# A change to a kernel

A Trainium2 kernel in raw Bass. Each change is traced through the code before it is run; then its result is given, and at the end why.

## The inputs

From the reference program:

~~~python
D_MODEL = 1024
BATCH = 1
SEQ = 128
DEPTH = 2
DEC_BATCH = 1
DEC_SEQ = 256
PAST_LEN = 128
GRID_W = 64
N_HEADS = 8
N_KV_HEADS = 2
HEAD_DIM = 64
GQA_GROUP = N_HEADS // N_KV_HEADS
AXIS_ROPE_DIM = HEAD_DIM // 2
ROPE_THETA = 10000.0
Q_BLOCK = 128
ATT_Q = N_HEADS * HEAD_DIM
ATT_KV = N_KV_HEADS * HEAD_DIM
CONV_CH = 512
CONV_K = 31
FOURIER_GROUPS = 4
FOURIER_GROUP_CH = 128
FOURIER_CH = FOURIER_GROUPS * FOURIER_GROUP_CH
SGU_GROUPS = 4
SGU_GROUP_CH = 128
SGU_CH = SGU_GROUPS * SGU_GROUP_CH
CHUNK = 128
FFN_DIM = 2816
N_SUBLAYERS = 3
N_MOD = 3 * N_SUBLAYERS
EVEN_IN = ATT_Q + 2 * ATT_KV + 2 * CONV_CH
EVEN_OUT = ATT_Q + CONV_CH
ODD_IN = FOURIER_CH + 2 * SGU_CH
ODD_OUT = FOURIER_CH + SGU_CH
N_EVEN = (DEPTH + 1) // 2
N_ODD = DEPTH // 2
RMS_EPS = 1e-6
LN_EPS = 1e-5
kernel_name = 'hybrid_diffusion_prefix_trunk_step'
_drawn_inputs = setup_inputs
def setup_inputs(seed: int = 0) -> dict:
    key = jax.random.key(seed)
    ks = jax.random.split(key, 25)
    def nrm(k, shape, s):
        return jax.random.normal(k, shape, jnp.float32) * s
    return {
        'x_prompt': nrm(ks[0], (BATCH, SEQ, D_MODEL), 1.0),
        'x_sample': nrm(ks[1], (DEC_BATCH, DEC_SEQ, D_MODEL), 1.0),
        'cache_k': nrm(ks[2], (DEC_BATCH, N_EVEN, PAST_LEN, N_KV_HEADS, HEAD_DIM), 1.0),
        'cache_v': nrm(ks[3], (DEC_BATCH, N_EVEN, PAST_LEN, N_KV_HEADS, HEAD_DIM), 1.0),
        'c': nrm(ks[4], (DEC_BATCH, D_MODEL), 1.0),
        'c_ctx': nrm(ks[5], (D_MODEL,), 1.0),
        'w_mod': nrm(ks[6], (DEPTH, D_MODEL, N_MOD * D_MODEL), 0.3 * D_MODEL ** -0.5),
        'b_mod': nrm(ks[7], (DEPTH, N_MOD * D_MODEL), 0.01),
        'norm_g': 1.0 + nrm(ks[8], (DEPTH, N_SUBLAYERS, D_MODEL), 0.05),
        'ffn_w_in': nrm(ks[9], (DEPTH, 2, D_MODEL, 2 * FFN_DIM), D_MODEL ** -0.5),
        'ffn_w_out': nrm(ks[10], (DEPTH, 2, FFN_DIM, D_MODEL), FFN_DIM ** -0.5),
        'ev_w_in': nrm(ks[11], (N_EVEN, D_MODEL, EVEN_IN), D_MODEL ** -0.5),
        'ev_w_out': nrm(ks[12], (N_EVEN, EVEN_OUT, D_MODEL), EVEN_OUT ** -0.5),
        'q_norm_g': 1.0 + nrm(ks[13], (N_EVEN, HEAD_DIM), 0.05),
        'k_norm_g': 1.0 + nrm(ks[14], (N_EVEN, HEAD_DIM), 0.05),
        'conv_w': nrm(ks[15], (N_EVEN, CONV_K, CONV_CH), CONV_K ** -0.5),
        'conv_b': nrm(ks[16], (N_EVEN, CONV_CH), 0.01),
        'conv_norm_g': 1.0 + nrm(ks[17], (N_EVEN, CONV_CH), 0.05),
        'conv_norm_b': nrm(ks[18], (N_EVEN, CONV_CH), 0.01),
        'od_w_in': nrm(ks[19], (N_ODD, D_MODEL, ODD_IN), D_MODEL ** -0.5),
        'od_w_out': nrm(ks[20], (N_ODD, ODD_OUT, D_MODEL), ODD_OUT ** -0.5),
        'sgu_norm_g': 1.0 + nrm(ks[21], (N_ODD, SGU_CH), 0.05),
        'sgu_norm_b': nrm(ks[22], (N_ODD, SGU_CH), 0.01),
        'sgu_w': nrm(ks[23], (N_ODD, SGU_GROUPS, CHUNK, CHUNK), CHUNK ** -0.5),
        'sgu_b': 1.0 + nrm(ks[24], (N_ODD, SGU_GROUPS, CHUNK), 0.01),
    }
def setup_inputs(seed=0):
    import zlib
    import numpy as np
    out = dict(_drawn_inputs(seed))
    spreads = {}
    factors = {'cache_k': 8.0,
     'cache_v': 8.0,
     'b_mod': 3.836,
     'q_norm_g': 8.0,
     'conv_b': 8.0,
     'conv_norm_g': 8.0,
     'conv_norm_b': 8.0,
     'sgu_norm_g': 8.0,
     'sgu_norm_b': 8.0,
     'sgu_b': 8.0}
    for name, (base, spread) in spreads.items():
        noise = np.random.default_rng([zlib.crc32(name.encode()), seed]).standard_normal(out[name].shape)
        drawn = base * np.exp(spread * noise) if base else spread * noise
        out[name] = __import__('jax').numpy.asarray(drawn.astype(out[name].dtype))
    for name, factor in factors.items():
        out[name] = (out[name] * factor).astype(out[name].dtype)
    return out
~~~

## The kernel

This version passes the check below. Parts that the changes do not touch are left out, as marked.

~~~python
from contextlib import ExitStack
import numpy as np
import concourse.bass as bass
import concourse.mybir as mybir
FP32 = mybir.dt.float32
F32R = mybir.dt.float32r
ALU = mybir.AluOpType
ACT = mybir.ActivationFunctionType
AX = mybir.AxisListType
P = 128
D_MODEL, CTX, LAT, PAST = 1024, 128, 256, 128
TOK = CTX + LAT
TT = TOK // P
SEGS = [(0, 0, CTX), (1, CTX, TOK)]
KT = D_MODEL // P
FFN = 2816
FT = FFN // P
HEADS, KV_HEADS, HD = 8, 2, 64
# ... lines 19 to 30 left out
RMS_EPS, LN_EPS = 1e-6, 1e-5
# ... lines 32 to 40 left out
FFN_OUT_UNITS = FT // 2
FFN_UNITS = FT + FFN_OUT_UNITS
# ... lines 43 to 63 left out
B_BMOD, B_CONV_B = 0, MODT
B_CN_G, B_CN_B, B_SN_G, B_SN_B = (B_CONV_B + CT * i for i in range(1, 5))
# ... lines 66 to 69 left out
def shape_constants():
    ident = np.eye(P, dtype=np.float32)
    swap = ident.reshape(P // 2, 2, P)[:, ::-1].reshape(P, P)
# ... lines 73 to 87 left out
    return (ident, np.ascontiguousarray(rope, dtype=np.float32), np.ascontiguousarray(fourier, dtype=np.float32))
# ... lines 89 to 115 left out
def modulation_pairs(w_mod):
    w = w_mod[0, :, 0:2 * D_MODEL].reshape(KT, P, 2, KT, P).transpose(3, 1, 0, 2, 4)
# ... lines 118 to 120 left out
def modulation_rows(w_mod):
    w = w_mod.transpose(0, 2, 1).reshape(2 * MODT, P, D_MODEL)[FIRST_TILES:]
    return np.ascontiguousarray(w, dtype=np.float32)
def build(nc, cache_k, cache_v, c, c_ctx, sgu_w, sgu_b, k_ident, k_rope, k_fourier, w_units, w_pairs, w_rows,
          x_cols, cond_cols, cols_a, cols_b, conv_cols, y_cols, new_cache_k, new_cache_v):
    ctx = ExitStack()
    with ctx:
        def sb(name, shape, dt=FP32, stack=ctx):
            return stack.enter_context(nc.sbuf_tensor(name, shape, dt))
        def sem(name):
            return ctx.enter_context(nc.semaphore(name))
# ... lines 132 to 135 left out
        w_hi = sb("w_hi", [P, RING, UNIT], F32R)
        m_raw = sb("m_raw", [P, MRING, UNIT])
        x = sb("x", [P, KT, TOK])
        a_hi = sb("a_hi", [P, KT, TOK], F32R)
        a_lo = sb("a_lo", [P, KT, TOK], F32R)
# ... lines 141 to 146 stand in the diff
        cond = sb("cond", [P, KT, COND_ROWS])
        cond_raw = sb("cond_raw", [P, 2 * KT])
        mod_pick = sb("mod_pick", [P, 2])
        mod_part = sb("mod_part", [P, 2, PAIR])
        scale_bias = sb("scale_bias", [P, KT])
# ... lines 152 to 155 left out
        stat = sb("stat", [P, 32])
        stat_row = sb("stat_row", [P, 32])
        warm = sb("warm", [P, 16])
        glu = sb("glu", [P, 1, TOK])
        r = ExitStack()
        h_hi = sb("h_hi", [P, FT, TOK], F32R, r)
        h_lo = sb("h_lo", [P, FT, TOK], F32R, r)
# ... lines 163 to 169 stand in the diff
        r.close()
        r = ExitStack()
        e_diag = sb("e_diag", [P, TT, P], stack=r)
        taps_buf = sb("taps_buf", [P, TAP_BUFS, CONV_N], stack=r)
        padded = sb("padded", [P, CT, PAD_N], stack=r)
# ... lines 175 to 207 left out
        ps = ctx.enter_context(nc.psum_tensor("ps", [P, 8, 512], FP32))
        raw_in = [sem(f"raw_in{i}") for i in range(RING)]
        hi_done = sem("hi_done")
        lo_done = sem("lo_done")
        unit_done = sem("unit_done")
        pair_in = [sem(f"pair_in{k}") for k in range(KT)]
        mod_used = sem("mod_used")
        tile_in = [sem(f"tile_in{i}") for i in range(TRING)]
        half_used, tile_used = sem("half_used"), sem("tile_used")
        rows_in, silu_rows = sem("rows_in"), sem("silu_rows")
        part_copied = sem("part_copied")
        cols_done = sem("cols_done")
        first_mods = sem("first_mods")
        first_sums = sem("first_sums")
        const_in, cond_in = sem("const_in"), sem("cond_in")
        x_in = [sem(f"x_in{h}") for h in range(2)]
        vectors_in = sem("vectors_in")
        setup = sem("setup")
        pick_ready = sem("pick_ready")
# ... lines 227 to 234 stand in the diff
        silu_done, h_hi_done = sem("silu_done"), sem("h_hi_done")
        prod_done, h_ready = sem("prod_done"), sem("h_ready")
        out_done = sem("out_done")
        e_in, e_zero, sig_done, glu_done, conv_done = (
            sem(n) for n in ("e_in", "e_zero", "sig_done", "glu_done", "conv_done"))
        qk_copied, qk_sq_done, qk_stat, qk_ms, qk_root, qk_wide_done, qk_bc, qk_normed = (
            sem(n) for n in ("qk_copied", "qk_sq_done", "qk_stat", "qk_ms", "qk_root", "qk_wide_done",
                             "qk_bc", "qk_normed"))
        swap_done, roped, e_t, e_tc, kdup_done, cache_out = (
            sem(n) for n in ("swap_done", "roped", "e_t", "e_tc", "kdup_done", "cache_out"))
        score_done, max_done, exp_done, prob_done, pt_done, pt_copied, pv_done = (
            sem(n) for n in ("score_done", "max_done", "exp_done", "prob_done", "pt_done", "pt_copied", "pv_done"))
        mix_hi, mix_ready = sem("mix_hi"), sem("mix_ready")
        tap_ready, tap_added = sem("tap_ready"), sem("tap_added")
        ln_mean_done, ln_xc, ln_sq, ln_stat, ln_ms, ln_root, ln_diag, ln_bc, ln_y = (
            sem(n) for n in ("ln_mean_done", "ln_xc", "ln_sq", "ln_stat", "ln_ms", "ln_root",
                             "ln_diag", "ln_bc", "ln_y"))
        ln_out = sem("ln_out")
        conv_summed, v_summed = sem("conv_summed"), sem("v_summed")
        ln_added = sem("ln_added")
        o_in, o_copied, o_t, o_tc, o_z_done, o_z_copied, o_sgu, o_bias, o_four = (
            sem(n) for n in ("o_in", "o_copied", "o_t", "o_tc", "o_z_done", "o_z_copied", "o_sgu", "o_bias",
# ... lines 257 to 264 left out
        def mod_rows(b):
            return m_raw[:, b // 2, b % 2 * D_MODEL:(b % 2 + 1) * D_MODEL]
        def cond_row(cnd):
            return mod_rows(TRING + cnd)
# ... lines 269 to 273 left out
        def _(sp):
            def load_unit(u, i=0):
                sp.wait_ge(unit_done, u + 1 + RING * i)
                sp.dma_start(w_raw[:, slot(u), :].unsqueeze(1),
# ... lines 278 to 280 left out
            def load_tile(n, i=0):
                sp.wait_ge(tile_used, n + 1 + sum(STEP_TILES) * i)
                sp.dma_start(mod_rows(n % TRING).unsqueeze(1),
                             w_rows[bass.ds(n + sum(STEP_TILES) * i, 1)].rearrange("t p n -> p t n")
                             ).then_inc(tile_in[n % TRING], 16)
            def load_ffn(s):
                u0, n = UNIT0[s], TILE0[s]
                if s == 0:
                    load_unit(u0)
                    load_pair(0)
                    load_pair(1)
                    load_unit(u0 + 1)
                    for k in range(2, KT):
                        load_pair(k)
                    load_unit(u0 + 2)
# ... lines 296 to 298 left out
                    for cnd, src in enumerate((c_ctx.unsqueeze(0), c)):
                        sp.dma_start(cond_row(cnd), src.to_broadcast([P, D_MODEL])).then_inc(rows_in, 16)
                else:
                    load_unit(u0)
                    load_unit(u0 + 1)
                    load_unit(u0 + 2)
# ... lines 305 to 308 left out
                for rounds, with_tiles in ((TILE_LOOPS[s], True), (LOOPS - TILE_LOOPS[s], False)):
                    if rounds:
                        with sp.Fori(0, rounds) as i:
                            for b in range(RING):
                                load_unit(u0 + 3 + RING * done + b, i)
# ... lines 314 to 318 left out
                for j, tiles in enumerate(TILES_OUT[s]):
                    load_unit(u0 + FT + 1 + j)
# ... lines 321 to 324 left out
            sp.dma_start(ident[:], k_ident).then_inc(const_in, 16)
# ... lines 326 to 343 left out
            for j in range(M1_UNITS):
                load_unit(u + j)
                if j == 3:
# ... lines 347 to 350 left out
                    for g in range(CT):
                        sp.dma_start(bs[:, g, :], sgu_b[0, g:g + 1, :].to_broadcast([P, P])).then_inc(o_in, 16)
            load_ffn(5)
            for d in range(KT):
                sp.wait_ge(x_ready, KT * N_SUB + d + 1)
                sp.dma_start(y_cols[:, d, :], x[:, d, :]).then_inc(out_done, 16)
            sp.wait_ge(out_done, 16 * KT)
            sp.wait_ge(cache_out, 32)
        @block.gpsimd
        def _(pool):
# ... lines 361 to 366 stand in the diff
                    if n > 1 or d > 1:
                        pool.wait_ge(acc_done, (ADDED - 1) * (n - 1) + d - 1)
                    first = n_sq[:, 0, :] if d == 1 else n_acc[:]
                    nc.gpsimd.tensor_tensor(n_acc[:], first, n_sq[:, d, :], ALU.add).then_inc(acc_done, 1)
# ... lines 371 to 379 left out
            for m, j in enumerate(POOL_TILES):
                acc = conv[:, j, :]
                for k in range(1, CONV_K):
# ... lines 383 to 386 left out
                    nc.gpsimd.tensor_tensor(acc, acc, taps_buf[:, n % TAP_BUFS, :], ALU.add).then_inc(tap_added, 1)
            pool.wait_ge(tap_added, len(POOL_TILES) * (CONV_K - 1))
            def add_channel_squares(m, sq):
                for j in range(1, CT):
# ... lines 391 to 393 left out
                    nc.gpsimd.tensor_tensor(sq[:, 0, :], sq[:, 0, :], sq[:, j, :], ALU.add).then_inc(ln_added, 1)
# ... lines 395 to 398 left out
            pool.wait_ge(acc_done, (ADDED - 1) * 4)
            for j in range(1, CT):
# ... lines 401 to 403 left out
                nc.gpsimd.tensor_tensor(o_vn[:, 0, 0:TOK], o_v[:, 0, :] if j == 1 else o_vn[:, 0, 0:TOK], o_v[:, j, :],
                                        ALU.add).then_inc(v_summed, 1)
            pool.wait_ge(v_summed, CT - 1)
            add_channel_squares(1, o_sq)
            pool.wait_ge(ln_added, 2 * (CT - 1))
# ... lines 409 to 415 stand in the diff
                nc.scalar.activation(cond[:, :, i:i + 1], cond_raw[:, i * KT:(i + 1) * KT].unsqueeze(2),
                                     ACT.Silu).then_inc(cond_ready, 1)
            def split(u, i=0):
                act.wait_ge(raw_in[slot(u)], 16 * (u // RING + 1) + 16 * i)
                act.wait_ge(unit_done, u + 1 + RING * i)
                nc.scalar.activation(w_hi[:, slot(u), :], w_raw[:, slot(u), :], ACT.Copy).then_inc(hi_done, 1)
            def preload(n, func):
                nc.scalar.activation(warm[:, n:n + 1], ones[:, 0:1], func)
# ... lines 424 to 433 stand in the diff
                        act.wait_ge(full_done, 2 * (KT * n + d) + cnd + 1)
                        nc.scalar.activation(a_hi[:, d, lo:hi], n_full[:, d, lo:hi], ACT.Identity,
                                             bias=m_shift[:, n, d, cnd:cnd + 1]).then_inc(a_hi_done, 1)
            def ffn(s):
                u0, f = UNIT0[s], FFN_AT[s]
                def step(t, b, i):
                    if u0 + t:
                        split(u0 + t + 2, i)
                    act.wait_ge(unit_done, RING + u0 + t + 1 + RING * i)
# ... lines 443 to 452 left out
                split(u0 + FT + 2)
                ahead = min(FFN_UNITS - FT - 2, UNITS - (u0 + FT + 3))
                with act.Fori(0, ahead // RING) as i:
                    for b in range(RING):
                        split(u0 + FT + 3 + b, i)
                for b in range(ahead // RING * RING, ahead):
                    split(u0 + FT + 3 + b)
                if s < 5:
                    split(u0 + FFN_UNITS + 1)
            norm_stats(0)
# ... lines 463 to 468 left out
            for cnd in range(2):
                nc.scalar.activation(cond_row(cnd), cond_row(cnd), ACT.Silu).then_inc(silu_rows, 1)
            ffn(0)
            norm_stats(1)
# ... lines 473 to 479 left out
            def tap_products(m, k0, k1):
                j = POOL_TILES[m]
                for k in range(k0, k1):
                    w = conv_wt[:, j, k:k + 1]
                    src = padded[:, j, k:k + CONV_N]
                    if k == 0:
                        act.wait_ge(glu_done, j + 1)
                        nc.scalar.activation(conv[:, j, :], src, ACT.Identity, scale=w,
                                             bias=vec_b[:, B_CONV_B + j:B_CONV_B + j + 1]).then_inc(tap_ready, 1)
# ... lines 489 to 492 left out
                    nc.scalar.activation(taps_buf[:, n % TAP_BUFS, :], src, ACT.Copy, scale=w).then_inc(tap_ready, 1)
# ... lines 494 to 498 left out
            for n in range(2, 5):
# ... lines 500 to 502 left out
                for h in range(2):
# ... lines 504 to 507 left out
                    if tile is not None:
                        act.wait_ge(qk_copied, m + 1)
                        nc.scalar.activation(qk_sq[:, tile, :], dst, ACT.Square).then_inc(qk_sq_done, 1)
# ... lines 511 to 518 left out
            nc.scalar.activation(stat_row[:, 0:30], stat[:, 0:30], ACT.Sqrt).then_inc(qk_root, 1)
# ... lines 520 to 534 left out
            for m in range(PAIR_STEPS + 1):
                if m < PAIR_STEPS:
# ... lines 537 to 542 left out
                    for h in range(2):
                        n = 2 * m + h
                        ins = nc.scalar.activation(probs(m)[:, h, 0:width], ps[:, SCORE_BANK[m % 2] + h, 0:width], ACT.Exp,
                                                   bias=smaxn[:, n:n + 1], scale=HD ** -0.5, accum_out=ssum[:, n:n + 1])
# ... lines 547 to 567 left out
            def layer_norm_root(m, src):
                for j in range(CT):
                    act.wait_ge(ln_xc, CT * m + j + 1)
                    nc.scalar.activation(qk_sq[:, j, :] if m == 0 else o_sq[:, j, :], src[:, j, :],
                                         ACT.Square).then_inc(ln_sq, 1)
                act.wait_ge(ln_ms, m + 1)
                nc.scalar.activation(stat_row[:, 0:TT], stat[:, 0:TT], ACT.Sqrt).then_inc(ln_root, 1)
# ... lines 575 to 577 left out
            for j in range(CT):
                act.wait_ge(ln_y, j + 1)
                nc.scalar.activation(qk[:, j, :], qk_sq[:, j, :], ACT.Silu, bias=vec_b[:, B_CN_B + j:B_CN_B + j + 1],
                                     scale=vec_b[:, B_CN_G + j:B_CN_G + j + 1]).then_inc(ln_out, 1)
# ... lines 582 to 595 left out
            for j in range(6):
# ... lines 597 to 602 left out
                if j == 2:
                    for k in range(CT):
                        act.wait_ge(ln_xc, CT + k + 1)
                        nc.scalar.activation(o_sq[:, k, :], o_v[:, k, :], ACT.Square).then_inc(ln_sq, 1)
                if j == 4:
                    act.wait_ge(ln_ms, 2)
                    nc.scalar.activation(stat_row[:, 0:TT], stat[:, 0:TT], ACT.Sqrt).then_inc(ln_root, 1)
            for j in range(CT):
                act.wait_ge(ln_y, CT + j + 1)
                nc.scalar.activation(o_v[:, j, :], o_sq[:, j, :], ACT.Identity, bias=vec_b[:, B_SN_B + j:B_SN_B + j + 1],
                                     scale=vec_b[:, B_SN_G + j:B_SN_G + j + 1]).then_inc(ln_out, 1)
# ... lines 614 to 619 left out
            for tt in range(TT):
                act.wait_ge(o_t, tt + 2)
                nc.scalar.activation(o_vn[:, tt, :], ps[:, O_VBANK[tt], :], ACT.Copy).then_inc(o_tc, 1)
            split(u + 8)
            for g in range(CT):
                act.wait_ge(o_four, g + 1)
                for _, lo, hi in SEGS:
                    nc.scalar.activation(a_hi[:, g, lo:hi], ps[:, 4 + g, lo:hi], ACT.Copy,
                                         scale=float((hi - lo) * P) ** -0.5).then_inc(mix_hi, 1)
# ... lines 629 to 634 left out
            norm_stats(5)
# ... lines 636 to 638 left out
        def _(dve):
            self_n = [0]
            def mark(ins):
                ins.then_inc(dve_self, 1)
                self_n[0] += 1
                return self_n[0]
            def split(u, i=0):
                dve.wait_ge(hi_done, u + 1 + RING * i)
                nc.vector.tensor_tensor(w_lo[:, slot(u), :], w_raw[:, slot(u), :], w_hi[:, slot(u), :].bitcast(FP32),
                                        ALU.subtract).then_inc(lo_done, 1)
# ... lines 649 to 653 left out
            def first_modulation(k):
                dve.wait_ge(cols_done, k + 1)
                nc.vector.tensor_scalar(m_shift[:, 0, k, :], ps[:, 7, 0:2], vec_a[:, A_BMOD + k:A_BMOD + k + 1], None, ALU.add)
                nc.vector.tensor_scalar(m_scale[:, 0, k, :], ps[:, 7, 2:4], scale_bias[:, k:k + 1],
                                        vec_a[:, A_NORM_G + k:A_NORM_G + k + 1], ALU.add, ALU.mult).then_inc(first_mods, 1)
            def mod_tile(n, i=0):
# ... lines 660 to 663 left out
                for cnd, out, done in ((0, row_products(), half_used), (1, mod_rows(n % TRING), tile_used)):
                    nc.vector.scalar_tensor_tensor(
                        out, mod_rows(n % TRING), 1.0, cond_row(cnd), ALU.mult, ALU.mult,
                        accum_out=mod_cols[:, bass.ds(FIRST_TILES + n + step * i, 1), cnd]).then_inc(done, 1)
            def mod_ready(tiles):
                dve.wait_ge(tile_used, TRING + tiles - FIRST_TILES)
            def bias(s, which):
                layer, m = s // 3, 3 * (s % 3) + which
                v, base = (vec_a, A_BMOD) if layer == 0 else (vec_b, B_BMOD)
                return v[:, base + m * KT:base + (m + 1) * KT].unsqueeze(2).to_broadcast([P, KT, 2])
# ... lines 674 to 676 left out
            def modulation_in(s):
                mod_ready((3 * s + 2) * KT)
                mark(nc.vector.tensor_tensor(m_shift[:, s], raw_mod(s, 0), bias(s, 0), ALU.add))
                dve.wait_ge(dve_self, mark(nc.vector.tensor_tensor(m_scale[:, s], raw_mod(s, 1), bias(s, 1), ALU.add)))
                g = vec_a[:, A_NORM_G + s * KT:A_NORM_G + (s + 1) * KT].unsqueeze(2).to_broadcast([P, KT, 2])
                dve.wait_ge(dve_self, mark(nc.vector.scalar_tensor_tensor(
                    m_scale[:, s], m_scale[:, s], 1.0, g, ALU.add, ALU.mult)))
            def modulation_gate(s):
                mod_ready(3 * (s + 1) * KT)
                n = mark(nc.vector.tensor_tensor(m_gate[:, s], raw_mod(s, 2), bias(s, 2), ALU.add))
                dve.wait_ge(dve_self, n)
                if s % 3 != 1:
                    dve.wait_ge(dve_self, mark(nc.vector.tensor_scalar(m_gate[:, s], m_gate[:, s], 0.5, None, ALU.mult)))
            def residual(s, d):
# ... lines 691 to 708 stand in the diff
                for cnd, lo, hi in SEGS:
                    dve.wait_ge(a_hi_done, 2 * (KT * n + d) + cnd + 1)
                    ins = nc.vector.scalar_tensor_tensor(a_lo[:, d, lo:hi], n_full[:, d, lo:hi],
                                                         m_shift[:, n, d, cnd:cnd + 1],
# ... lines 713 to 723 stand in the diff
                def step(t, b, i, tiles):
                    if u0 + t:
                        split(u0 + t + 2, i)
                    dve.wait_ge(silu_done, FT * f + t + 1 + RING * i)
                    nc.vector.tensor_tensor(glu[:, 0, :], glu[:, 0, :], ps[:, 2 * b + 1, 0:TOK],
                                            ALU.mult).then_inc(prod_done, 1)
# ... lines 730 to 748 left out
                n += sum(STEP_TILES) * TILE_LOOPS[s]
                for j, tiles in enumerate(TILES_OUT[s]):
                    if u0 + FT + 2 + j < UNITS:
                        split(u0 + FT + 2 + j)
                    for _ in range(tiles):
# ... lines 754 to 763 stand in the diff
                    else:
                        dve.wait_ge(unit_done, RING + u0 + FFN_UNITS)
                    residual(s, d)
            dve.sem_inc(lo_done, RING)
            dve.sem_inc(tile_used, TRING)
# ... lines 769 to 771 left out
            nc.vector.tensor_reduce(mod_pick[:], ident[:].rearrange("p (a b) -> p b a", a=4)[:, 0:2, :], axis=AX.X,
                                    op=ALU.add).then_inc(pick_ready, 1)
            for h in range(2):
                dve.wait_ge(x_in[h], 16)
                dve.sem_inc(x_ready, KT // 2)
            dve.wait_ge(vectors_in, 16)
            dve.wait_ge(dve_self, mark(nc.vector.tensor_scalar(
                scale_bias[:], vec_a[:, A_BMOD + KT:A_BMOD + 2 * KT], 1.0, None, ALU.add)))
            for d in range(1, KT):
                dve.wait_ge(sq_done, d + 1)
                if d > 1:
# ... lines 783 to 794 stand in the diff
            first_modulation(1)
            dve.wait_ge(first_mods, 2)
            scaled(0, 1)
            low(0, 1)
            part_copy(2)
            split(1)
            first_modulation(2)
            for k in range(2, KT):
                dve.wait_ge(first_mods, k + 1)
                scaled(0, k)
                if k + 1 < KT:
                    part_copy(k + 1)
                low(0, k)
                if k + 1 < KT:
                    first_modulation(k + 1)
# ... lines 810 to 816 stand in the diff
            def taps(j, k0, k1):
                for k in range(k0, k1):
                    if k == 0:
                        ins = nc.vector.tensor_scalar(conv[:, j, :], padded[:, j, 0:CONV_N], conv_wt[:, j, 0:1],
                                                      vec_b[:, B_CONV_B + j:B_CONV_B + j + 1], ALU.mult, ALU.add)
                    else:
                        dve.wait_ge(dve_self, tap_at[j])
                        ins = nc.vector.scalar_tensor_tensor(conv[:, j, :], padded[:, j, k:k + CONV_N],
                                                             conv_wt[:, j, k:k + 1], conv[:, j, :], ALU.mult, ALU.add)
                    if k < CONV_K - 1:
                        tap_at[j] = mark(ins)
                    else:
                        ins.then_inc(conv_done, 1)
            def glu_mul(j):
                dve.wait_ge(sig_done, j + 1)
                dve.wait_ge(e_zero, 1)
                for sgm, lo, hi in SEGS:
                    ins = nc.vector.tensor_tensor(padded[:, j, PAD_AT[sgm]:PAD_AT[sgm] + hi - lo],
                                                  e_sig[:, j % 2, lo:hi], ps[:, GLU_BANK[j], lo:hi], ALU.mult)
# ... lines 836 to 850 left out
            nc.vector.tensor_scalar(stat[:, 0:NS], ps[:, 6, 0:NS], 1.0 / HD, RMS_EPS, ALU.mult, ALU.add).then_inc(qk_ms, 1)
            dve.wait_ge(qk_root, 1)
            dve.wait_ge(dve_self, mark(nc.vector.reciprocal(stat_row[:, 0:NS], stat_row[:, 0:NS])))
            nc.vector.tensor_copy(qk_wide[:], stat_row[:, 0:NS].unsqueeze(2).to_broadcast([P, NS, HD])).then_inc(qk_wide_done, 1)
# ... lines 855 to 857 left out
            for j in range(QT + 1):
                dve.wait_ge(qk_bc, j + 1)
                col = B_QG if j < QT else B_KG
                nc.vector.scalar_tensor_tensor(qk[:, j, :], qk[:, j, :], vec_b[:, col:col + 1], ps[:, BC_BANKS[j], 0:TOK],
                                               ALU.mult, ALU.mult).then_inc(qk_normed, 1)
            dve.wait_ge(e_in, 48)
            dve.wait_ge(qk_normed, QT + 1)
            a = mark(nc.vector.tensor_tensor(rot[:], qk[:, :, CTX:], rope[:, R_COS:R_COS + LAT].unsqueeze(1)
                                             .to_broadcast([P, QT + 1, LAT]), ALU.mult))
            dve.wait_ge(dve_self, a)
            dve.wait_ge(swap_done, 1)
            for lo, hi, bank in SWAP_BANKS:
                n = hi - lo
                a = mark(nc.vector.tensor_tensor(qk[:, lo:hi, CTX:], ps[:, bank, 0:n * LAT].rearrange("p (c b) -> p c b", c=n),
                                                 rope[:, R_SIN:R_SIN + LAT].unsqueeze(1).to_broadcast([P, n, LAT]), ALU.mult))
            dve.wait_ge(dve_self, a)
            nc.vector.tensor_tensor(qk[:, :, CTX:], qk[:, :, CTX:], rot[:], ALU.add).then_inc(roped, 1)
# ... lines 875 to 878 left out
            def attention(m):
                width = CTX if m % TT == 0 else LAT + PAST
# ... lines 881 to 883 left out
                a = mark(nc.vector.tensor_reduce(smax[:, at], ps[:, bank:bank + 2, 0:width], axis=AX.X, op=ALU.max))
                dve.wait_ge(dve_self, a)
                nc.vector.tensor_scalar(smaxn[:, at], smax[:, at], -(HD ** -0.5), None, ALU.mult).then_inc(max_done, 1)
            def normalize(m):
                width = CTX if m % TT == 0 else LAT + PAST
                dve.wait_ge(exp_done, m + 1)
                dve.wait_ge(dve_self, mark(nc.vector.reciprocal(srec[:, 2 * m:2 * m + 2], ssum[:, 2 * m:2 * m + 2])))
                for h in range(2):
                    buf = probs(m)[:, h, 0:width]
                    ins = nc.vector.tensor_scalar(buf, buf, srec[:, 2 * m + h:2 * m + h + 1], None, ALU.mult)
# ... lines 894 to 915 left out
            dve.wait_ge(dve_self, mark(nc.vector.tensor_tensor(conv_sum(), conv[:, 0, :], conv[:, 1, :], ALU.add)))
            dve.wait_ge(dve_self, mark(nc.vector.tensor_tensor(conv_sum(), conv_sum(), conv[:, 2, :], ALU.add)))
            dve.wait_ge(tap_added, len(POOL_TILES) * (CONV_K - 1))
            nc.vector.tensor_tensor(conv_sum(), conv_sum(), conv[:, 3, :], ALU.add).then_inc(conv_summed, 1)
            def layer_norm(m, src, dst, sq, at):
                dve.wait_ge(ln_mean_done, m + 1)
                for j in range(CT):
                    for sgm, lo, hi in SEGS:
                        ins = nc.vector.tensor_tensor(dst[:, j, lo:hi], src[:, j, at[sgm]:at[sgm] + hi - lo],
                                                      ps[:, 4, lo:hi], ALU.subtract)
                    ins.then_inc(ln_xc, 1)
            def layer_norm_scale(m, bank, diag):
                dve.wait_ge(ln_stat, m + 1)
                nc.vector.tensor_scalar(stat[:, 0:TT], ps[:, bank, 0:TT], 1.0 / CONV_CH, LN_EPS, ALU.mult, ALU.add).then_inc(ln_ms, 1)
                dve.wait_ge(ln_root, m + 1)
                dve.wait_ge(dve_self, mark(nc.vector.reciprocal(stat[:, 8:8 + TT], stat_row[:, 0:TT])))
                for tt in range(TT):
                    ins = nc.vector.tensor_scalar(diag[:, tt, :], ident[:], stat[:, 8 + tt:9 + tt], None, ALU.mult)
# ... lines 934 to 941 left out
            for j in range(CT):
                nc.vector.tensor_tensor(qk_sq[:, j, :].rearrange("p (a b) -> p a b", a=TT),
                                        qk[:, j, :].rearrange("p (a b) -> p a b", a=TT),
                                        ps[:, 4:4 + TT, TOK:], ALU.mult).then_inc(ln_y, 1)
# ... lines 946 to 949 left out
            modulation_in(2)
            for d in range(KT):
                if d % 4 < 3:
                    dve.wait_ge(y_done, (KT - 1) + (d // 4) * 3 + d % 4 + 1)
# ... lines 954 to 966 stand in the diff
            split(u + 3)
            split(u + 4)
            layer_norm(1, o_v, o_v, o_sq, [0, CTX])
            split(u + 5)
# ... lines 971 to 974 left out
            for j in range(CT):
                nc.vector.tensor_tensor(o_sq[:, j, :], o_v[:, j, :], ps[:, 4, 0:TOK], ALU.mult).then_inc(ln_y, 1)
            split(u + 8)
            for g in range(CT):
                dve.wait_ge(mix_hi, 2 * QT + 2 * g + 2)
                for _, lo, hi in SEGS:
                    ins = nc.vector.scalar_tensor_tensor(a_lo[:, g, lo:hi], ps[:, 4 + g, lo:hi], float((hi - lo) * P) ** -0.5,
                                                         a_hi[:, g, lo:hi].bitcast(FP32), ALU.mult, ALU.subtract)
# ... lines 983 to 985 left out
            for g in range(CT):
                dve.wait_ge(o_sgu, g + 1)
                a = mark(nc.vector.tensor_tensor(o_sq[:, g, :].rearrange("p (a b) -> p a b", a=TT),
                                                 ps[:, g, 0:TOK].rearrange("p (a b) -> p a b", a=TT),
                                                 bs[:, g:g + 1, :].to_broadcast([P, TT, P]), ALU.add))
                dve.wait_ge(dve_self, a)
                dve.wait_ge(o_copied, 12)
                nc.vector.tensor_tensor(o_sq[:, g, :], o_sq[:, g, :], o_u[:, g, :], ALU.mult).then_inc(o_bias, 1)
# ... lines 994 to 1001 left out
            modulation_in(5)
            for d in range(KT):
                if d % 4 < 3:
                    dve.wait_ge(y_done, 3 * (KT - 1) + 6 + (d // 4) * 3 + d % 4 + 1)
# ... lines 1006 to 1012 stand in the diff
        def _(pe):
            mm = nc.tensor.matmul
            def three(out, whi, wlo, mhi, mlo, start, stop):
                mm(out, whi, mhi, start=start, stop=False)
                mm(out, whi, mlo, start=False, stop=False)
                return mm(out, wlo, mhi, start=False, stop=stop)
# ... lines 1019 to 1049 left out
            def mod_sums(k):
# ... lines 1051 to 1053 left out
                for t in range(KT):
                    j = t % 4
                    ins = mm(ps[32 * j:32 * j + 32, SUM_BANK[k % 2], 0:PAIR], cond[:, t, :],
                             first_pair(k)[:, t * PAIR:(t + 1) * PAIR], start=t < 4, stop=t >= 4)
                ins.then_inc(mod_used, 1)
            def mod_columns(k):
# ... lines 1060 to 1062 left out
                for q in range(PAIR_TILES):
                    ins = mm(ps[:, 7, 2 * q:2 * q + 2], mod_part[:, k % 2, q * P:(q + 1) * P], mod_pick[:], start=True, stop=True)
                ins.then_inc(cols_done, 1)
            def token_sums(out, src, k, last):
                for tt in range(TT):
                    ins = mm(out[:, tt:tt + 1], src[:, tt * P:(tt + 1) * P], ones[:, 0:1], start=(k == 0 and tt == 0),
                             stop=last, skip_group_check=True)
                return ins
            def spread(bank, diag):
                for tt in range(TT):
# ... lines 1073 to 1087 stand in the diff
            def norm(n):
                norm_sums(n)
                keep_busy(BUSY_SUMS)
                norm_spread(n)
                keep_busy(BUSY_SPREAD)
            def ffn(s):
                u0, f = UNIT0[s], FFN_AT[s]
                def step(t, i):
                    pe.wait_ge(prod_done, FT * f + t + 1 + RING * i)
                    in_unit(u0 + t, 2 * (t % RING), i)
                if s:
                    first_units(u0, (0, 2), s)
# ... lines 1100 to 1114 left out
                out_unit(u0 + FT, 0, 0, True)
                pe.wait_ge(h_ready, 1 + FT * (f + 1))
                rounds = (FFN_OUT_UNITS - 2) // RING
                with pe.Fori(0, rounds) as i:
                    for b in range(RING):
                        out_unit(u0 + FT + 1 + b, 1 + b, i)
                for t in range(1 + RING * rounds, FFN_OUT_UNITS - 1):
                    out_unit(u0 + FT + t, t, 0)
                u = u0 + FFN_UNITS - 1
# ... lines 1124 to 1130 left out
            def proj_out(u, kt0, d0, last, ready, beside=None):
# ... lines 1132 to 1138 left out
                                    a_hi[:, kt0 + k, :], a_lo[:, kt0 + k, :], not last and k == 0, last and k == 3)
                    if last:
                        ins.then_inc(y_done if d < 3 else unit_done, 1)
                    if d == 2 and beside is not None:
                        beside()
# ... lines 1144 to 1150 stand in the diff
            token_sums(ps[:, 0, :], n_acc[:], 0, True).then_inc(stat_done, 1)
            keep_busy(BUSY_SUMS)
            norm_spread(0)
            pe.wait_ge(cond_ready, 2)
            mod_sums(0)
# ... lines 1156 to 1183 left out
            def qk_sums(j):
                pe.wait_ge(qk_sq_done, (j + 1) % (QT + 1) + 1)
                for tt in range(TT):
                    n = 2 * (TT * j + tt)
                    ins = mm(ps[:, 6, n:n + 2], qk_sq[:, j, tt * P:(tt + 1) * P], pick_half[:], start=True, stop=True)
# ... lines 1189 to 1197 left out
            nc.tensor.transpose(ps[:, 2, 0:P], ck_nat[:], ident[:])
            for tt in range(TT):
                ins = nc.tensor.transpose(ps[:, 3, tt * P:(tt + 1) * P], v_raw[:, tt * P:(tt + 1) * P], ident[:])
# ... lines 1201 to 1207 left out
            for j in range(QT + 1):
                for tt in range(TT):
                    n = 2 * (TT * j + tt)
                    ins = mm(ps[:, BC_BANKS[j], tt * P:(tt + 1) * P], qk_wide[:, n:n + 2, :].rearrange("p a b -> p (a b)"),
                             ident[:], start=True, stop=True)
                ins.then_inc(qk_bc, 1)
            pe.wait_ge(qk_normed, 3)
            for lo, hi, bank in SWAP_BANKS:
                for j in range(lo, hi):
                    pe.wait_ge(qk_normed, j + 1)
                    ins = mm(ps[:, bank, (j - lo) * LAT:(j - lo + 1) * LAT], rope[:, R_SWAP:R_SWAP + P], qk[:, j, CTX:],
                             start=True, stop=True)
            ins.then_inc(swap_done, 1)
            nc.tensor.transpose(ps[:, 3, 0:P], qk[:, QT, 0:CTX], ident[:]).then_inc(e_t, 1)
# ... lines 1222 to 1226 left out
            def scores(m):
                j, tt = m // TT, m % TT
# ... lines 1229 to 1246 left out
            def values(m):
                j, tt = m // TT, m % TT
# ... lines 1249 to 1271 left out
            def variances(m, sq, bank):
                pe.wait_ge(ln_added, (CT - 1) * (m + 1))
                token_sums(ps[:, bank, :], sq[:, 0, :], 0, True).then_inc(ln_stat, 1)
# ... lines 1275 to 1297 left out
            means(o_vn[:, 0, 0:TOK], [0, CTX])
# ... lines 1299 to 1304 left out
            spread(4, o_diag).then_inc(ln_bc, 1)
            pe.wait_ge(o_in, 16 * (2 + CT))
            for n in range(2 * TT):
                tt, h = n // 2, n % 2
# ... lines 1309 to 1312 left out
                for gg in range(2):
                    ins = mm(ps[:, O_ZBANK[n], gg * 2 * P:(gg + 1) * 2 * P], o_f[:, 2 * h + gg, tt * P:(tt + 1) * P],
# ... lines 1315 to 1317 left out
            for g in range(CT):
                ins = nc.tensor.transpose(ps[:, 6, g * P:(g + 1) * P], ws_nat[:, g, :], ident[:])
# ... lines 1320 to 1322 left out
            for tt in range(TT):
                for j in range(CT):
                    ins = nc.tensor.transpose(ps[:, O_VBANK[tt], j * P:(j + 1) * P], o_v[:, j, tt * P:(tt + 1) * P], ident[:])
# ... lines 1326 to 1328 left out
            for g in range(CT):
                for cs in range(2):
                    z = slice(g * 2 * P + cs * P, g * 2 * P + (cs + 1) * P)
                    mm(ps[:, 4 + g, 0:CTX], o_z[:, 0, z], fourier[:, F_CTX + cs * P:F_CTX + (cs + 1) * P],
                       start=cs == 0, stop=cs == 1)
                for cs in range(2):
                    z = slice(g * 2 * P + cs * P, g * 2 * P + (cs + 1) * P)
                    for lt in range(2):
                        at = F_LAT + (2 * lt + cs) * LAT
                        ins = mm(ps[:, 4 + g, CTX:TOK], o_z[:, 1 + lt, z], fourier[:, at:at + LAT],
# ... lines 1339 to 1341 left out
            for g in range(CT):
                for tt in range(TT):
                    ins = mm(ps[:, g, tt * P:(tt + 1) * P], o_vn[:, tt, g * P:(g + 1) * P], ws_t[:, g, :], start=True, stop=True)
# ... lines 1345 to 1352 left out
FFN_AT = {0: 0, 2: 1, 3: 2, 5: 3}
M_Y = {0: 0, 2: 6, 3: 6, 5: 12}
O_BANK = [0, 2, 6, 0, 2, 6]
O_ZBANK = [0, 1, 2, 3, 5, 0]
O_VBANK = [7, 1, 2]
GLU_BANK = [0, 6, 4, 6]
QKV_BANK = {2: 2, 3: 4, 4: 0}
BC_BANKS = [0, 1, 2, 3, 7]
# ... lines 1361 to 1371 stand in the diff
_OUTS = [(P, KT, TOK), (1, 1, CTX, KV_HEADS, HD), (1, 1, CTX, KV_HEADS, HD)]
def kernel(**inputs):
    import concourse.bacc as bacc
    from concourse.bass_utils import run_bass_kernel_spmd
    nc = bacc.Bacc("TRN2", target_bir_lowering=False, num_devices=1, dynamic_dma_scratch_size=2048)
# ... lines 1377 to 1398 left out
    y = np.ascontiguousarray(y.transpose(2, 1, 0)).reshape(1, TOK, D_MODEL)
    return y[:, :CTX], y[:, CTX:], new_cache_k, new_cache_v
~~~

## The check

Each version is built for the chip and then run in the instruction-level simulator with its race detector on. The run must end, and the outputs must be finite and agree with the reference within bounds. A version can fail by a data race, a semaphore race, a deadlock, NaN or inf, wrong values, a read of memory that it has not written, or a refusal by the build. The simulator fills memory that was never written with NaN and refuses most reads of bytes that still belong to an earlier tile.

## Change 1, to the kernel above

~~~diff
--- before.py
+++ after.py
@@ -141,6 +141,7 @@
         ident = sb("ident", [P, P])
         ones = sb("ones", [P, P])
         ones_mean = sb("ones_mean", [P, P])
+        eps = sb("eps", [P, 1])
         vec_a = sb("vec_a", [P, A_ROWS])
         vec_b = sb("vec_b", [P, B_ROWS])
         conv_wt = sb("conv_wt", [P, CT, CONV_K])
@@ -163,7 +164,6 @@
         r.close()
         r = ExitStack()
         n_sq = sb("n_sq", [P, KT, TOK], stack=r)
-        n_diag = sb("n_diag", [P, TT, P], stack=r)
         n_acc = sb("n_acc", [P, TOK], stack=r)
         n_full = sb("n_full", [P, KT, TOK], stack=r)
         p_raw = sb("p_raw", [P, KT - MRING, UNIT], stack=r)
@@ -227,8 +227,9 @@
         cond_ready = sem("cond_ready")
         x_ready = sem("x_ready")
         y_done = sem("y_done")
-        sq_done, stat_done, ms_done, root_done, diag_done, bc_done = (
-            sem(n) for n in ("sq_done", "stat_done", "ms_done", "root_done", "diag_done", "bc_done"))
+        half_ready = sem("half_ready")
+        sq_done, stat_done, root_done, rms_done, bc_done = (
+            sem(n) for n in ("sq_done", "stat_done", "root_done", "rms_done", "bc_done"))
         full_done, a_hi_done, a_ready = sem("full_done"), sem("a_hi_done"), sem("a_ready")
         dve_self = sem("dve_self")
         acc_done = sem("acc_done")
@@ -361,6 +362,7 @@
             nc.gpsimd.memset(cond[:], 0.0).then_inc(setup, 1)
             nc.gpsimd.memset(ones[:], 1.0).then_inc(setup, 1)
             nc.gpsimd.memset(ones_mean[:], 1.0 / CONV_CH).then_inc(setup, 1)
+            nc.gpsimd.memset(eps[:], RMS_EPS).then_inc(setup, 1)
             def add_squares(n):
                 for d in range(1, ADDED):
                     pool.wait_ge(sq_done, KT * n + d + 1)
@@ -409,7 +411,7 @@
             add_squares(5)
         @block.scalar
         def _(act):
-            act.wait_ge(setup, 2)
+            act.wait_ge(setup, 4)
             nc.scalar.activation(warm[:, 15:16], ones[:, 0:1], ACT.Silu)
             act.wait_ge(cond_in, 16)
             for i in range(2):
@@ -424,10 +426,18 @@
             def norm_stats(n):
                 preload(n, ACT.Sqrt)
                 for d in range(KT):
-                    act.wait_ge(x_ready, KT * n + d + 1)
-                    nc.scalar.activation(n_sq[:, d, :], x[:, d, :], ACT.Square).then_inc(sq_done, 1)
-                act.wait_ge(ms_done, n + 1)
-                nc.scalar.activation(stat[:, 4:4 + TT], stat[:, 0:TT], ACT.Sqrt).then_inc(root_done, 1)
+                    pieces = [(0, TOK)]
+                    if n and d == KT - 1:
+                        act.wait_ge(half_ready, n)
+                        pieces = [(0, CTX), (CTX, TOK)]
+                    for lo, hi in pieces:
+                        if lo or len(pieces) == 1:
+                            act.wait_ge(x_ready, KT * n + d + 1)
+                        ins = nc.scalar.activation(n_sq[:, d, lo:hi], x[:, d, lo:hi], ACT.Square)
+                    ins.then_inc(sq_done, 1)
+                act.wait_ge(stat_done, n + 1)
+                nc.scalar.activation(stat[:, 4:4 + TT], ps[:, 0, 0:TT], ACT.Sqrt, scale=1.0 / D_MODEL,
+                                     bias=eps[:]).then_inc(root_done, 1)
             def norm(n, d0=0, d1=KT):
                 for d in range(d0, d1):
                     for cnd, lo, hi in SEGS:
@@ -691,18 +701,16 @@
                 for cnd, lo, hi in SEGS:
                     ins = nc.vector.scalar_tensor_tensor(x[:, d, lo:hi], ps[:, d, lo:hi], m_gate[:, s, d, cnd:cnd + 1],
                                                          x[:, d, lo:hi], ALU.mult, ALU.add)
+                    if d == KT - 1 and cnd == 0:
+                        ins.then_inc(half_ready, 1)
                 ins.then_inc(x_ready, 1)
-            def norm_stats(n):
-                dve.wait_ge(stat_done, n + 1)
-                nc.vector.tensor_scalar(stat[:, 0:TT], ps[:, 0, 0:TT], 1.0 / D_MODEL, RMS_EPS,
-                                        ALU.mult, ALU.add).then_inc(ms_done, 1)
+            def inverse_rms(n):
                 dve.wait_ge(root_done, n + 1)
-                dve.wait_ge(dve_self, mark(nc.vector.reciprocal(stat[:, 8:8 + TT], stat[:, 4:4 + TT])))
-                nc.vector.tensor_tensor(n_diag[:], ident[:].unsqueeze(1).to_broadcast([P, TT, P]),
-                                        stat[:, 8:8 + TT].unsqueeze(2).to_broadcast([P, TT, P]), ALU.mult).then_inc(diag_done, 1)
+                nc.vector.reciprocal(stat[:, 8:8 + TT], stat[:, 4:4 + TT]).then_inc(rms_done, 1)
             def scaled(n, d):
                 for cnd, lo, hi in SEGS:
-                    nc.vector.scalar_tensor_tensor(n_full[:, d, lo:hi], ps[:, BC_BANK[n], lo:hi],
+                    dve.wait_ge(bc_done, 2 * n + (cnd + 1 if n else 2))
+                    nc.vector.scalar_tensor_tensor(n_full[:, d, lo:hi], ps[:, BC_BANK[min(n, 1)][cnd], lo:hi],
                                                    m_scale[:, n, d, cnd:cnd + 1], x[:, d, lo:hi],
                                                    ALU.mult, ALU.mult).then_inc(full_done, 1)
             def low(n, d):
@@ -713,11 +721,12 @@
                                                          a_hi[:, d, lo:hi].bitcast(FP32), ALU.add, ALU.subtract)
                 ins.then_inc(a_ready, 1)
             def norm(n):
-                dve.wait_ge(bc_done, n + 1)
-                for d in range(KT + 1):
+                scaled(n, 0)
+                low(n, 0)
+                for d in range(1, KT + 1):
                     if d < KT:
                         scaled(n, d)
-                    if d >= 1:
+                    if d >= 2:
                         low(n, d - 1)
             def ffn(s):
                 u0, f, n = UNIT0[s], FFN_AT[s], TILE0[s]
@@ -754,10 +763,10 @@
                         mod_tile(n)
                         n += 1
                 if s < 5:
-                    split(u0 + FFN_UNITS + 1)
+                    modulation_in(s + 1)
                 modulation_gate(s)
                 if s < 5:
-                    modulation_in(s + 1)
+                    split(u0 + FFN_UNITS + 1)
                 for d in range(KT):
                     if d < KT - 1:
                         dve.wait_ge(y_done, (KT - 1) * f + M_Y[s] + d + 1)
@@ -783,12 +792,11 @@
                     dve.wait_ge(first_sums, d - 1)
                 nc.vector.tensor_tensor(n_acc[:], n_sq[:, 0, :] if d == 1 else n_acc[:], n_sq[:, d, :],
                                         ALU.add).then_inc(first_sums, 1)
-            norm_stats(0)
+            inverse_rms(0)
             part_copy(0)
             split(0)
             first_modulation(0)
             part_copy(1)
-            dve.wait_ge(bc_done, 1)
             dve.wait_ge(first_mods, 1)
             scaled(0, 0)
             low(0, 0)
@@ -810,7 +818,7 @@
             split(2)
             dve.wait_ge(vectors_in, 48)
             ffn(0)
-            norm_stats(1)
+            inverse_rms(1)
             norm(1)
             u = UNIT0[1]
             tap_at = {}
@@ -954,13 +962,13 @@
                 else:
                     dve.wait_ge(unit_done, RING + u + 10 + d // 4)
                 residual(1, d)
-            norm_stats(2)
+            inverse_rms(2)
             norm(2)
             ffn(2)
-            norm_stats(3)
+            inverse_rms(3)
             norm(3)
             ffn(3)
-            norm_stats(4)
+            inverse_rms(4)
             norm(4)
             u = UNIT0[4]
             split(u + 2)
@@ -1006,7 +1014,7 @@
                 else:
                     dve.wait_ge(unit_done, RING + u + 9 + d // 4)
                 residual(4, d)
-            norm_stats(5)
+            inverse_rms(5)
             norm(5)
             ffn(5)
         @block.tensor
@@ -1073,15 +1081,19 @@
                     ins = mm(ps[:, bank, tt * P:(tt + 1) * P], ones[:], diag[:, tt, :], start=True, stop=True)
                 return ins
             def norm_sums(n):
-                for d in range(ADDED, KT):
-                    pe.wait_ge(sq_done, KT * n + d + 1)
-                    token_sums(ps[:, 0, :], n_sq[:, d, :], d - ADDED, False)
-                keep_busy(2)
+                pe.wait_ge(sq_done, KT * n + ADDED + 1)
+                token_sums(ps[:, 0, :], n_sq[:, ADDED, :], 0, False)
                 pe.wait_ge(acc_done, (ADDED - 1) * n)
-                token_sums(ps[:, 0, :], n_acc[:], 1, True).then_inc(stat_done, 1)
+                token_sums(ps[:, 0, :], n_acc[:], 1, False)
+                pe.wait_ge(sq_done, KT * n + KT)
+                token_sums(ps[:, 0, :], n_sq[:, KT - 1, :], 2, True).then_inc(stat_done, 1)
             def norm_spread(n):
-                pe.wait_ge(diag_done, n + 1)
-                spread(BC_BANK[n], n_diag).then_inc(bc_done, 1)
+                pe.wait_ge(rms_done, n + 1)
+                for tt in range(TT):
+                    ins = mm(ps[:, BC_BANK[min(n, 1)][min(tt, 1)], tt * P:(tt + 1) * P], stat[:, 8 + tt:9 + tt].to_broadcast([P, P]), ident[:],
+                             start=True, stop=True)
+                    if tt != 1:
+                        ins.then_inc(bc_done, 1)
             def keep_busy(n):
                 for _ in range(n):
                     mm(ps[:, IDLE_BANK, 0:P], ones[:], ident[:], start=True, stop=True)
@@ -1144,7 +1156,7 @@
                 if not last:
                     ins.then_inc(unit_done, 1)
             pe.sem_inc(unit_done, RING)
-            pe.wait_ge(setup, 3)
+            pe.wait_ge(setup, 4)
             pe.wait_ge(const_in, 16)
             keep_busy(BUSY_OPENING)
             pe.wait_ge(first_sums, KT - 1)
@@ -1361,11 +1373,11 @@
 SWAP_BANKS = [(0, 2, 2), (2, 4, 0), (4, 5, 1)]
 ADDED = KT - 2
 BUSY_OPENING = 22
-IDLE_BANK, BUSY_SUMS, BUSY_SPREAD = 1, 5, 8
+IDLE_BANK, BUSY_SUMS, BUSY_SPREAD = 1, 2, 6
 SCORE_BANK = [4, 2]
 PAIR_STEPS = QT * TT
 SUM_BANK = [6, 4]
-BC_BANK = [5, 5, 7, 7, 7, 7]
+BC_BANK = [(5, 5), (4, 5)]
 _INS = ["cache_k", "cache_v", "c", "c_ctx", "sgu_w", "sgu_b"]
 _VECTORS = ["b_mod", "norm_g", "conv_b", "conv_norm_g", "conv_norm_b", "sgu_norm_g", "sgu_norm_b", "q_norm_g", "k_norm_g"]
 _PROJECTIONS = ["ffn_w_in", "ffn_w_out", "ev_w_in", "ev_w_out", "od_w_in", "od_w_out"]
~~~

### Trace

1. Hunks in order.
 - `eps` [P,1] is allocated. `n_diag` (3·128·4 = 1536 bytes) leaves the shared region, so `n_acc`, `n_full`, `p_raw` move down.
 - Semaphores: `half_ready` and `rms_done` are new, `ms_done` and `diag_done` go.
 - Pool: memset of `eps`, a fourth `setup`. ACT and PE wait for 4.
 - ACT `norm_stats`: the last square comes in two pieces for n≥1; Sqrt reads `ps[:, 0, 0:TT]` with scale and bias.
 - DVE: `half_ready` in `residual`; `inverse_rms`; `bc_done` waits inside `scaled`; `norm` reordered; `modulation_in`, gate and `split` reordered.
 - PE: `norm_sums` reordered, `norm_spread` uses `stat` broadcast, fewer `keep_busy`.
 - `BC_BANK` becomes [(5, 5), (4, 5)].

2. `setup`. Pool increments on `cond`, `ones`, `ones_mean`, `eps`: total 4, and its block starts with these. `act.wait_ge(setup, 4)` waits for the whole total, so `eps[:]` is written before Sqrt, and PE's wait for 4 can be met.

3. Half square, n=1. Does ACT read `x[:, 7, 0:128]` too early? `residual(0, 7)` increments `half_ready` to 1 on the cnd 0 instruction, and ACT waits `half_ready` ≥ 1. The second piece waits `x_ready` ≥ 16. DVE meanwhile writes 128:384, which is disjoint. At n=5 `residual(4, 7)` makes it 5. The sixth increment has no waiter. For n=0 the piece is whole and waits `x_ready` ≥ 8, supplied by the two `sem_inc`. `sq_done` rises only on the second piece; ACT is strict FIFO, so the first piece is covered, and the total stays 8 per norm.

4. Could the early piece overwrite `n_sq[:, 7]` still being read by PE in norm n−1? ACT itself waited `stat_done` ≥ n in that norm, and in `norm_sums` the increment is now on the matmul that reads `n_sq[:, KT - 1]`; the opening, norm 0, has PE read only `n_acc`. Closed there. In between, the region holds other tensors: for an FFN, `h_hi` tiles 0 to 7 lie under `n_sq`, and PE has passed them before the `y_done` that precedes the residual.

5. Accumulation in bank 0. `n_sq[:, 6]` has k=0, with start only at tt=0: the bank's bits clear, column 0 overwrites, columns 1 and 2 find clear bits and overwrite. `n_acc` k=1 adds squares 0..5, `n_sq[:, 7]` k=2 adds with stop. All eight channels are counted once. Waits at n=1: `sq_done` 15, `acc_done` 5, `sq_done` 16. Pool gives 5 per norm from n=1, so n=5 needs 25 and gets it. Bank 0 was last read by `residual(…, 0)`, before `x_ready` and hence before square 6.

6. Sqrt. `ps[:, 0, 0:TT]` is read by ACT after `stat_done` ≥ n+1. Does PE collide? `keep_busy` writes bank 1, and PE then stops at `rms_done`, which follows `root_done`. DVE is itself waiting `root_done`, with residual 7 finished. No second engine is in bank 0. The value is sqrt(sum/1024 + 1e-6), as before. A [P,1] bias pointer and a PSUM source are legal for ScalarE.

7. `stat`. ACT writes 4:7, DVE reads it after `root_done` and writes 8:11, PE reads 8:11 after `rms_done` ≥ n+1. When is 8:11 rewritten? In sublayer 1 by the `stat[:, 0:NS]` write, after DVE has waited `bc_done` ≥ 4 in `scaled(1, …)`, which comes from the last matmul, tt=2. PE matmuls complete in program order, so all three reads are finished. ACT's next write to 4:7 follows `x_ready` values that DVE raised later than its reciprocal.

8. Spread values. The stationary operand is column r[k] repeated over 128 columns, the moving one is `ident`; out[m, n] = Σ r[k]·ident[k, n] = r[n]. This equals the old ones·diag product. The zero step stays in the free dimension, partitions step one row, and both operands are fp32. The Trainium skill's step limit for fast weight load does not apply, since fp32 does not use it. No printed rule refuses it.

9. Counts and banks. n=0: all tt go to bank 5, increments at tt=0 and tt=2, DVE waits 2 before reading: no overlap with PE. n=1: tt=0 to bank 4 makes 3; tt=1,2 to bank 5 make 4. DVE waits 3 for `ps[:, 4, 0:128]`, 4 for `ps[:, 5, 128:384]`. While DVE reads bank 4, PE writes bank 5, so no collision. n=5: 11 and 12. The third matmul's start clears bits only, so tt=1 data stays.

10. Are banks 4 and 5 free for n≥1? Residuals 4 and 5 have been read before `rms_done`. After the spread, FFN first units use banks from `(0, 2)`, i.e. 0 to 3; unit 2 comes after unit 0, which needs every `a_ready`, raised after `scaled(n, 7)`. Odd sublayer 4: `O_BANK` is 0, 2, 6, away from 4 and 5. Sublayer 1: units 0 and 1 would be `GLU_BANK` 0 and 6, then `QKV_BANK` 2, 4: bank 4 appears only in unit 3. The call of `first_units` there is left out. `IDLE_BANK` 1 is apart.

11. DVE `norm`: scaled 0, low 0, scaled 1, scaled 2, low 1, ..., scaled 7, low 6, low 7. Each low occurs once, in order. `low(n, 0)` waits `a_hi_done` 16n+1 and 16n+2; ACT needs `full_done` 16n+1 and 16n+2, both already issued. No cycle. In the opening, `scaled(0, 0)` waits `bc_done` ≥ 2; PE spreads right after `rms_done`, before `mod_sums(0)`, so `part_copy(0)` cannot block it.

12. `modulation_in(s + 1)` ahead of the gate waits for more tiles: tile (3s+5)·8 against 3(s+1)·8. Are they processed already? `tile_used` comes from DVE's own `mod_tile`, and none lies between the old and new place, so the wait is met. The moved `split` depends on ACT's `hi_done` only, whose ACT split ends `ffn`; PE's y results do not need that unit's low part.

13. Region shift. `n_acc` now covers 12288..13824 and `n_full` 13824..26112 from the region base, formerly 13824..15360 and 15360..27648. FFN: PE's last two h tiles start at 30720, above `n_full`; `n_acc` lies on tile 8, read long before. Writes of h follow all `a_ready`. For the `e_` region, the zeroing of `padded` may lie under these bytes, and its wait on Pool is left out, so that order cannot be shown here. The top moves downwards, so prefetched tensors above the old end remain clear.

14. Removed waits: `ms_done` and `diag_done` have no printed user left. DVE's lost `stat_done` wait is implied by `root_done`. Space shrinks overall.

15. Weighing: no printed line yields a fault. The riskiest new access is DVE's read of bank 4 while PE still writes the spread, closed by `dve.wait_ge(bc_done, 2 * n + (cnd + 1 if n else 2))` and the bank split. What remains open is the unseen ordering of aliased `e_` tensors against the shifted `n_full`, and the builder's view of the zero-step stationary operand. The forecast is a pass.

Verdict before the run: it passes the check (chance of passing: 84 in 100).

### Result

The version passed the check. It also gave the right result on a Trainium2 chip.

## Why change 1 passed

A near version failed with a data race:

~~~text
PsumBankConflict: PSUM bank conflict (core 0): DVE READ(ps) and the earlier PE WRITE(ps) both use PSUM bank 5, partitions 0-31, and nothing orders them: the earlier instruction is PE instruction #1708 and engine DVE is only synchronized with PE instructions through #1706.
Prior Instruction I-5486 :  PE Matmult out=[dt.float32@ps_set+2816:[[4096, 128], [1, 128]]] in=[dt.float32@ident_set:[[128, 128], [1, 128]], dt.float32@stat_set+10:[[32, 128], [0, 128]]] start_tensor_calc=True stop_tensor_calc=True tile_size=(128, 128) tile_position=(0, 0)  update:S[bc_done]++1
[cut]
~~~

From that version to this one:

~~~diff
--- before.py
+++ after.py
@@ -710,6 +710,6 @@
             def scaled(n, d):
                 for cnd, lo, hi in SEGS:
-                    dve.wait_ge(bc_done, 2 * n + cnd + 1)
-                    nc.vector.scalar_tensor_tensor(n_full[:, d, lo:hi], ps[:, BC_BANK[n], lo:hi],
+                    dve.wait_ge(bc_done, 2 * n + (cnd + 1 if n else 2))
+                    nc.vector.scalar_tensor_tensor(n_full[:, d, lo:hi], ps[:, BC_BANK[min(n, 1)][cnd], lo:hi],
                                                    m_scale[:, n, d, cnd:cnd + 1], x[:, d, lo:hi],
                                                    ALU.mult, ALU.mult).then_inc(full_done, 1)
@@ -1091,5 +1091,5 @@
                 pe.wait_ge(rms_done, n + 1)
                 for tt in range(TT):
-                    ins = mm(ps[:, BC_BANK[n], tt * P:(tt + 1) * P], stat[:, 8 + tt:9 + tt].to_broadcast([P, P]), ident[:],
+                    ins = mm(ps[:, BC_BANK[min(n, 1)][min(tt, 1)], tt * P:(tt + 1) * P], stat[:, 8 + tt:9 + tt].to_broadcast([P, P]), ident[:],
                              start=True, stop=True)
                     if tt != 1:
@@ -1378,5 +1378,5 @@
 PAIR_STEPS = QT * TT
 SUM_BANK = [6, 4]
-BC_BANK = [5, 5, 7, 7, 7, 7]
+BC_BANK = [(5, 5), (4, 5)]
 _INS = ["cache_k", "cache_v", "c", "c_ctx", "sgu_w", "sgu_b"]
 _VECTORS = ["b_mod", "norm_g", "conv_b", "conv_norm_g", "conv_norm_b", "sgu_norm_g", "sgu_norm_b", "q_norm_g", "k_norm_g"]
~~~

The spread is the easiest place to break. DVE starts on the first segment while PE still writes columns 128:384.

The near version waited `2 * n + cnd + 1` with all three matmuls in one bank. Its message names the pair. PE #1708 writes at offset 2816 = 5·512 + 256, from `stat_set+10`, so it is tt=2 in bank 5. DVE was ordered only through #1706, the tt=0 matmul two instructions earlier. Different columns do not help.

The PSUM skill page gives the rule: two engines may not use one bank × quadrant at once, whatever the address. The message applies it.

Here, for n≥1, `BC_BANK[min(n, 1)][min(tt, 1)]` puts tt=0 in bank 4 and tt=1, 2 in bank 5. `dve.wait_ge(bc_done, 2 * n + (cnd + 1 if n else 2))` admits the read of bank 4 at 2n+1 and of bank 5 at 2n+2. For n=0 both segments share bank 5, and the wait is 2, after the last matmul. MATMULs complete in program order, so the count covers all three. The old kernel put one `bc_done` increment on the last spread matmul and waited for it before any read.

The trace in hindsight. Step 9 decided it: counts 2, then 3 and 4, then 11 and 12, with banks, recount correctly.

Step 4 is imprecise for the last channel: "the `y_done` that precedes the residual". For d = 7 the printed FFN wait is `dve.wait_ge(unit_done, RING + u0 + FFN_UNITS)`, which also orders PE's reads.

Step 10 is false in "bank 4 appears only in unit 3": `GLU_BANK[2]` is 4 too. Which unit uses it is not printed, so that closure and the FFN order of units rest on left-out lines.

Step 13 also rests on a left-out wait. Step 14's "Space shrinks overall" is not shown: `n_diag` left a region that `h_hi`, `h_lo` and other tensors share in turn, and `eps` was added outside it. The pass settles for the checker the doubts over the aliased tensors and the zero-step operand, and the chip run gave the right result.

To carry over. When a reader is released after part of a group of matmuls, check that the matmuls still outstanding write another PSUM bank or quadrant than the one being read; disjoint columns of one bank are not enough.
